# A change to a kernel

A Trainium2 kernel in raw Bass. Each change is traced through the code before it is run; then its result is given, and at the end why.

## The inputs

From the reference program:

~~~python
D_MODEL = 1024
BATCH = 1
SEQ = 256
DEPTH = 1
D_MIX = D_MODEL
EPS = 1e-6
NEG = -1e30
FORCE = 1e6
F_FLOOR = 1e-30
NSA_HEADS = 8
NSA_KV_GROUPS = 2
NSA_HD = 64
CMP_LEN = 32
CMP_STRIDE = 16
CMP_HID = 256
SEL_BLOCK = 64
SEL_TOPK = 16
SEL_QBLOCK = 32
WINDOW = 512
WIN_QBLOCK = 128
HG_HEADS = 4
HG_DK = 128
HG_DV = 128
HG_CHUNK = 64
D_FF = 2752
NSA_WIDTH = NSA_HEADS * NSA_HD
HG_WIDTH = HG_HEADS * HG_DV
KV_W = NSA_KV_GROUPS * NSA_HD
IN_SIZES = (NSA_WIDTH, KV_W, KV_W, KV_W, KV_W, KV_W, KV_W, NSA_HEADS * 3,
            HG_HEADS * HG_DK, HG_HEADS * HG_DK, HG_WIDTH, HG_WIDTH)
IN_COLS = sum(IN_SIZES)
IN_SPLITS = tuple(int(v) for v in np.cumsum(IN_SIZES)[:-1])
DEPTH_2 = 2
N_A = DEPTH_2 // 2
N_B = DEPTH_2 - N_A
PLE_DIM = 256
FOX_HEADS = 16
FOX_HEAD_DIM = D_MODEL // FOX_HEADS
FOX_IN = 3 * D_MODEL + FOX_HEADS
FOX_GATE_BIAS = 3.0
MLA_HEADS = 16
QK_NOPE_DIM = 128
QK_ROPE_DIM = 64
V_HEAD_DIM = 128
Q_LORA_RANK = 384
KV_LORA_RANK = 256
ROPE_THETA = 10000.0
def setup_inputs(seed=0):
    out = dict(first_inputs(seed))
    for name, value in second_inputs(seed + 1).items():
        if name != "x":
            out[name + "_2"] = value
    return out
def setup_inputs(seed=0):
    import zlib
    import numpy as np
    out = dict(_drawn_inputs(seed))
    spreads = {}
    factors = {'ffn1_norm': 5.764,
     'mix_norm': 4.595,
     'cmp_pos_k': 8.0,
     'cmp_pos_v': 22.148,
     'hgrn_out_norm': 7.341,
     'ffn2_norm': 8.0,
     'final_norm': 2.926,
     'ple_b_gate_2': 8.0,
     'fox_b_f_2': 44.448,
     'mla_q_norm_2': 8.0,
     'kv_norm_2': 8.0}
    for name, (base, spread) in spreads.items():
        noise = np.random.default_rng([zlib.crc32(name.encode()), seed]).standard_normal(out[name].shape)
        drawn = base * np.exp(spread * noise) if base else spread * noise
        out[name] = __import__('jax').numpy.asarray(drawn.astype(out[name].dtype))
    for name, factor in factors.items():
        out[name] = (out[name] * factor).astype(out[name].dtype)
    return out
~~~

## The kernel

This version passes the check below. Parts that the changes do not touch are left out, as marked.

~~~python
from contextlib import ExitStack
import numpy as np
import concourse.bass as bass
from concourse import mybir
F32 = mybir.dt.float32
F32R = mybir.dt.float32r
U32 = mybir.dt.uint32
ALU = mybir.AluOpType
ACTF = mybir.ActivationFunctionType
AX_X = mybir.AxisListType.X
P = 128
SEQ = 256
TB = SEQ // P
D = 1024
KD = D // P
# ... lines 16 to 19 left out
FF_TILES = 22
GU = KD * 2 * P
# ... lines 22 to 42 left out
CHUNK = 3072
RAW_SLOTS = 4
# ... lines 45 to 80 left out
        self.engine = engine
        self.seen = {}
    def wait_ge(self, sem, value):
        if value > self.seen.get(id(sem), 0):
            self.engine.wait_ge(sem, value)
            self.seen[id(sem)] = value
class Own:
    def __init__(self, line, sem):
        self.line, self.sem, self.n = line, sem, 0
# ... lines 90 to 97 left out
        self.name, self.source, self.cols, self.at = name, source, cols, at
        self.pieces = cuts if name == "mla_up" else list(zip(cuts, cuts[1:]))
        self.packed = False
        self.apart = name in ("fox_v", "hg_g") and at == 1
        self.slot = self.landed = self.pair = self.before = None
        self.hi_at = self.lo_at = None
def weight_stream(t):
# ... lines 105 to 125 left out
    chunks, first, place = [], {}, {}
    def take(name, i):
        n, _, cols = t[name].shape
# ... lines 129 to 147 left out
    for i, c in enumerate(chunks):
        c.slot = i % RAW_SLOTS
# ... lines 150 to 156 left out
        c.pair = len(paired) % 2
        c.before = paired[-2] if len(paired) >= 2 else None
        paired.append(i)
    order = [(i, j) for i in split for j in range(len(chunks[i].pieces))]
# ... lines 161 to 168 stand in the diff
            order.remove((apart, piece))
            order.insert(at + piece, (apart, piece))
    for c in chunks:
        c.hi_at, c.lo_at = ([0] * len(c.pieces) for _ in range(2))
    for n, (i, j) in enumerate(order):
        chunks[i].hi_at[j] = chunks[i].lo_at[j] = n + 1
# ... lines 175 to 177 left out
FFN = ("ffn_a", "ffn_b", "ffn_c", "ffn_d", "ffn_e", "ffn_f")
FFN_NORM = (1, 3, 4, 6, 8, 10)
# ... lines 180 to 185 stand in the diff
def build(nc, t, out):
    with ExitStack() as ctx:
        def sb(name, shape, dt=F32, on=ctx):
            return on.enter_context(nc.sbuf_tensor(name, shape, dt))
        def sem(name):
            return ctx.enter_context(nc.semaphore(name))
        pe, act, dve, pool, sp = (Line(e) for e in (nc.tensor, nc.scalar, nc.vector, nc.gpsimd, nc.sync))
        chunks, first, place = weight_stream(t)
        w_landed = [sem(f"w_landed_{i}") for i in range(RAW_SLOTS)]
        x_landed = [sem(f"x_landed_{b}") for b in range(TB)]
        gains_landed, ident_landed, const_landed, small_landed = (
            sem(n) for n in ("gains_landed", "ident_landed", "const_landed", "small_landed"))
        out_gain_landed, cmp_landed, kvq_landed, ple_landed, out_landed = (
            sem(n) for n in ("out_gain_landed", "cmp_landed", "kvq_landed", "ple_landed", "out_landed"))
        cum_out_landed, cum_in_landed = sem("cum_out_landed"), sem("cum_in_landed")
        w_hi_made, w_lo_made = sem("w_hi_made"), sem("w_lo_made")
        out_used = sem("out_used")
        acc_made, added, squared, rooted, normed, turned, xT_hi_made, xT_lo_made, x_scaled = (
# ... lines 204 to 213 stand in the diff
        xn = sb("xn", [P, TB, D])
        with ExitStack() as lent:
            lent_x = sb("lent_x", [P, 2 * KD * SEQ], on=lent)
        xT = sb("xT", [P, KD, 2, SEQ], F32R)
        xT_hi, xT_lo = xT[:, :, 0, :], xT[:, :, 1, :]
        gains = sb("gains", [P, 2 * D])
        const = sb("const", [P, N_CONST])
        sig = [sb(f"ff_silu{i}", [P, SEQ]) for i in range(2)]
        up_sum = sb("ff_up", [P, SEQ])
        with ExitStack() as lent:
            lent_h = sb("lent_h", [P, 4 * SEQ], on=lent)
        hT_hi = [sb(f"hT_hi{i}", [P, SEQ], F32R) for i in range(2)]
# ... lines 226 to 232 stand in the diff
        row_sums = sb("row_sums", [P, TB, 2])
        square_sums = sb("square_sums", [P, TB, 2])
        minus_mean = sb("minus_mean", [P, TB])
# ... lines 236 to 241 stand in the diff
            return const[0:rows, a:a + n]
        def bcast(ap, axis, shape):
            return ap.unsqueeze(axis).to_broadcast(shape)
        ident = cst("ident")
        def half_of(h):
            return slice(512 * h, 512 * (h + 1))
        def tok_of(b):
            return slice(b * P, (b + 1) * P)
        def downs_signalled(f):
            return sum(FF_TILES - n for n in HELD[:f])
        def freed(i, upto):
            c = chunks[i]
            at = c.at
            if c.name in FFN:
                f = FFN.index(c.name)
                if upto <= GU:
                    return gate_up_made, FF_TILES * f + at + 1
                if at < FF_TILES - HELD[f]:
                    return down_made, downs_signalled(f) + at + 1
                return acc_made, 4 * FFN_NORM[f]
            return {
                "hg_g": (mix_tile, 3), "nsa_a": (mix_tile, 7), "nsa_v": (mix_tile, 9),
                "hg_fq": (mix_tile, 11 + 2 * at), "hg_v": (mix_tile, 19 + 2 * at), "nsa_b": (mix_tile, 24),
                "nsa_c": (mix_tile, 26), "w_out1": (out_used, 1 + at), "w_out2": (acc_made, 8),
                "fox_f": (fox_tile, 4), "fox_v": (fox_tile, 3 + 2 * at), "fox_qk": (fox_tile, 11 + 2 * at),
                "fox_o1": (out_used, 3 + at), "fox_o2": (acc_made, 20),
                "ple0_p": (proj_made, 4), "ple0_g1": (out_used, 5 + at), "ple0_g2": (acc_made, 28),
                "kv_down1": (mla_tile, 2), "kv_down2": (mla_tile, 4), "mla_dq": (mla_tile, 6),
# ... lines 270 to 285 stand in the diff
            a, b = c.pieces[piece]
            if c.packed and b <= GU:
                units = raw[c.slot][:, a:b].rearrange("p (g u) -> p g u", u=P)[:, :, 0:64]
                return units, [w[c.pair][:, a // 2:b // 2].rearrange("p (g u) -> p g u", u=64) for w in (w_hi, w_lo)]
            if is_held(c, piece):
                return raw[c.slot][:, a:b], [w[:, c.at % 2, :] for w in (held_hi, held_lo)]
# ... lines 292 to 298 stand in the diff
            a, b = c.pieces[piece]
            act.wait_ge(w_landed[c.slot], c.landed)
            if is_held(c, piece):
                f = FFN.index(c.name)
# ... lines 303 to 313 stand in the diff
                act.wait_ge(acc_made, 4 * FFN_NORM[FFN.index(c.name) - 1])
# ... lines 315 to 321 stand in the diff
            c = chunks[i]
            dve.wait_ge(w_hi_made, c.hi_at[piece])
            src, (hi, lo) = split_views(c, piece)
            nc.vector.tensor_tensor(lo, src, hi.bitcast(F32), ALU.subtract).then_inc(w_lo_made, 1)
        def wait_split(line, i, a=0, b=CHUNK):
            c = chunks[i]
            for j, (p, q) in enumerate(c.pieces):
                if p < b and q > a:
                    line.wait_ge(w_lo_made, c.lo_at[j])
# ... lines 331 to 366 left out
        def pe_turn(n, src, pieces=range(4)):
            for p in pieces:
                b, half = piece_of(n, p)
                k0, bank = 4 * half, psum[4 + 2 * b + half]
                if n not in BY_BLOCKS:
                    pe_warm((10 if n else 12, 3, 2, 0)[p])
                pe.wait_ge(normed, 4 * n + p + 1)
                for i in range(4):
                    ins = nc.tensor.transpose(bank[:, i * P:(i + 1) * P], src[:, b, (k0 + i) * P:(k0 + i + 1) * P], ident)
                ins.then_inc(turned, 1)
        def pe_first(n, src, i, tiles):
            hi, lo = w_hi[chunks[i].pair], w_lo[chunks[i].pair]
            front, back = range(KD // 2), range(KD // 2, KD)
# ... lines 380 to 394 left out
            def products(signal=None):
                pe_turn(n, src, (0, 1, 2) if n else range(4))
                pe.wait_ge(xT_hi_made, 4 * n + front_pieces(n))
# ... lines 398 to 400 left out
                pe.wait_ge(xT_lo_made, 4 * n + front_pieces(n))
                of_low(front)
                pe.wait_ge(xT_hi_made, 4 * n + 4)
                of_high(back)
                pe.wait_ge(xT_lo_made, 4 * n + 4)
# ... lines 406 to 418 stand in the diff
        def hT_of(f, i):
            return i % 2 if i < FF_TILES - 2 or HELD[f] == 2 else 2 + i % 2
        def block_tokens(n, i, width, o, b, a_hi, a_lo):
# ... lines 422 to 426 left out
            for k in range(KD):
                pe.wait_ge(xT_hi_made, 4 * n + 2 * b + 1 + k // 4)
                c = slice(width * k, width * (k + 1))
                nc.tensor.matmul(o, a_hi[:, k, tok_of(b)], hi[:, c], start=(k == 0), stop=False)
                nc.tensor.matmul(o, a_hi[:, k, tok_of(b)], lo[:, c], start=False, stop=False)
            for k in range(KD):
                pe.wait_ge(xT_lo_made, 4 * n + 2 * b + 1 + k // 4)
                ins = nc.tensor.matmul(o, a_lo[:, k, tok_of(b)], hi[:, width * k:width * (k + 1)], start=False, stop=(k == KD - 1))
# ... lines 435 to 477 stand in the diff
                wait_split(pe, c, 0, GU)
                if i >= 3:
# ... lines 480 to 485 stand in the diff
                    feature_major(gate, hi, lo, lambda k: P * k, KD, xT_hi, xT_lo, range(KD)).then_inc(gate_up_made, 1)
                    return
                feature_major(gate, hi, lo, lambda k: 2 * P * k, KD, xT_hi, xT_lo, range(KD))
                feature_major(up, hi, lo, lambda k: 2 * P * k + P, KD, xT_hi, xT_lo, range(KD)).then_inc(gate_up_made, 1)
            def down(i, b, halves=(0, 1)):
                c, s = at + i, hT_of(f, i)
                wait_split(pe, c, GU, FF_COLS)
                pe.wait_ge(h_lo_made, FF_TILES * f + i + 1)
                r = slice(0, 64 if chunks[at + i].packed else P)
                if s >= 2:
                    hi, lo = held_hi[r, i % 2, :], held_lo[r, i % 2, :]
                else:
                    hi, lo = (w[chunks[c].pair][r, GU:FF_COLS] for w in (w_hi, w_lo))
                return [token_major(psum[2 * b + half][:, :], hi, lo, lambda j: 512 * half, 512, (0,),
# ... lines 500 to 506 stand in the diff
                    down(i - 1, 1)[1].then_inc(down_made, 1)
                elif i > held and HELD[f] > 2:
                    down(i - 1, 0)
            if HELD[f] == 2:
                down(FF_TILES - 2, 1)
                down(FF_TILES - 2, 0)
                for b in range(TB):
                    for ins in down(FF_TILES - 1, b):
                        ins.then_inc(acc_made, 1)
                return
            down(held, 1, (0,))
            for ins in down(FF_TILES - 1, 0):
                ins.then_inc(acc_made, 1)
# ... lines 520 to 524 left out
        def pe_out(names, a_hi, a_lo, k_tiles, per, signal=None, banks=(0, 1, 2, 3), by_blocks=False, begun=False,
# ... lines 526 to 531 left out
            for c, b in turns:
                i = todo[c]
                wait_split(pe, i)
                ks = list(range(c * per, min(c * per + per, k_tiles)))
# ... lines 536 to 557 left out
        def act_squares(n, src, mean, blocks=range(TB)):
# ... lines 559 to 580 left out
        def act_turn(n, pieces=range(4)):
            for p in pieces:
                hi, _, got = turned_views(n, p)
# ... lines 584 to 588 left out
        def behind_ffn(f):
# ... lines 590 to 594 left out
            late = {"ffn_d": 1, "ffn_f": 1}.get(FFN[f], 2)
            return [(nxt, 0), (nxt, 1)], [(nxt + 1, j) for j in range(late)]
        def act_ffn(f, aside=lambda: None, later=lambda: None):
            at, n0 = first[FFN[f]], FF_TILES * f
            def activate(i):
                s, z = i % 2, hT_of(f, i)
                gate = ff_banks(f, i)[0]
                r = slice(0, 64 if chunks[at + i].packed else P)
                if by_two_sums(f, i):
                    act.wait_ge(gate_summed, summed_tiles(f, i))
                    gate = sig[s][:, :]
                else:
                    act.wait_ge(gate_up_made, n0 + i + 1)
                if i >= 2:
                    act.wait_ge(h_lo_made, n0 + i - 1)
                nc.scalar.activation(sig[s][r, :], gate[r, :], ACTF.Silu).then_inc(silu_made, 1)
                act.wait_ge(h_made, n0 + i + 1)
                if z >= 2:
                    if f:
                        act.wait_ge(acc_made, 4 * FFN_NORM[f - 1])
# ... lines 615 to 625 stand in the diff
                split_hi(at + i + 1, 2)
                if i == 2:
# ... lines 628 to 638 stand in the diff
            for i, piece in late:
                split_hi(i, piece)
        def act_split(i, a=0, b=None):
            for piece in range(a, len(chunks[i].pieces) if b is None else b):
                split_hi(i, piece)
# ... lines 644 to 705 left out
        def dve_rms_blocks(n, apply, squares=lambda: None, second=lambda: None, scale=0.5, low_first=False):
            for b in range(TB):
                if b and low_first:
                    dve_lows(n, 0)
                dve_add(n, b, scale)
                if b and not low_first:
                    dve_lows(n, 0)
                elif not b:
                    squares()
                dve_mean(n, b, RMS_EPS)
                if b:
                    second()
                for half in range(2):
                    apply(n, b, half_of(half))
            dve_lows(n, 1)
# ... lines 721 to 723 left out
        def dve_ffn(f, aside=lambda: None, later=lambda: None):
            at, n0 = first[FFN[f]], FF_TILES * f
            def activate(i):
                s, z = i % 2, hT_of(f, i)
                gate, up = ff_banks(f, i)
                if by_two_sums(f, i):
                    dve.wait_ge(gate_up_made, n0 + i + 1)
                    nc.vector.tensor_reduce(sig[s][:, :], gate.rearrange("p (two s) -> p s two", two=2), AX_X, ALU.add).then_inc(gate_summed, 1)
                    m = dve_own.step(nc.vector.tensor_reduce(up_sum[:, :], up.rearrange("p (two s) -> p s two", two=2), AX_X, ALU.add))
                    dve_own.wait(m)
                    up = up_sum[:, :]
                dve.wait_ge(silu_made, n0 + i + 1)
                r = slice(0, 64 if chunks[at + i].packed else P)
                up = gate[64:P, :] if chunks[at + i].packed else up
                nc.vector.tensor_tensor(sig[s][r, :], sig[s][r, :], up, ALU.mult).then_inc(h_made, 1)
# ... lines 739 to 749 stand in the diff
                split_lo(at + i + 1, 2)
                if i == 2:
# ... lines 752 to 765 stand in the diff
                split_lo(i, piece)
# ... lines 767 to 771 left out
        var_made = sem("var_made")
        mix_tile, nsa_copied, hv_copied, gate_sig_made, gate_made_hg = (
            sem(n) for n in ("mix_tile", "nsa_copied", "hv_copied", "gate_sig_made", "hg_gate_made"))
        lb_diff_made, lb_exp_made, fk_sig_made, q_sig_made, q_made, floor_made, logs_made = (
            sem(n) for n in ("lb_diff_made", "lb_exp_made", "fk_sig_made", "q_sig_made", "q_made", "floor_made", "logs_made"))
        gates_sig_made, gates_made = sem("gates_sig_made"), sem("gates_made")
# ... lines 778 to 792 left out
        with ExitStack() as scope:
# ... lines 794 to 804 left out
            with ExitStack() as lent:
                mix_ahead = mt("ahead", [P, 2, GU], F32R, lent)
# ... lines 807 to 847 left out
        def pe_mixer():
# ... lines 849 to 901 left out
            def scores(k):
                qt, rows, _ = nsa_rows(k)
# ... lines 904 to 914 left out
            def values(h):
                g, p = h // 4, pT[h % 2]
                _, _, rows = nsa_rows(h)
# ... lines 918 to 1011 left out
        def act_mixer():
# ... lines 1013 to 1095 left out
            def value_hi(h):
                _, _, rows = nsa_rows(h)
# ... lines 1098 to 1103 left out
            def copy_cross(u):
                h, _ = units[u]
# ... lines 1106 to 1122 left out
            for k in range(STEPS + 2):
# ... lines 1124 to 1142 left out
                elif k == 4:
                    decays(3)
                elif k == STEPS:
# ... lines 1146 to 1151 stand in the diff
            dve.wait_ge(small_landed, 16)
            nc.vector.tensor_tensor(lb_diff, lb, lb, ALU.subtract).then_inc(lb_diff_made, 1)
# ... lines 1154 to 1162 left out
        def dve_mixer():
# ... lines 1164 to 1234 left out
            def right(h):
# ... lines 1236 to 1238 left out
                for l in range(8):
                    dst, src = runs(m[:, l, :], l)[:, :, 1, :], runs(v, l)[:, :, 1, :]
                    ins = nc.vector.tensor_tensor(dst, dst, src, ALU.mult)
                ins.then_inc(right_made, 1)
            def left(h):
                m, v = decayed[h], hk[:, h, :]
                dve.wait_ge(decays_made, h + 1)
                for l in range(8):
                    dst, src = runs(m[:, l, :], l)[:, :, 0, :], runs(v, l)[:, :, 0, :]
# ... lines 1248 to 1290 left out
            def value_lo(h):
                _, _, rows = nsa_rows(h)
# ... lines 1293 to 1323 left out
            for k in range(STEPS + 2):
# ... lines 1325 to 1356 left out
                    gated_weights(k)
                if k == 1:
# ... lines 1359 to 1364 stand in the diff
            def left(h):
                m, v = decayed[h], hk[:, h, :]
                pool.wait_ge(decays_made, h + 1)
                for l in range(8):
                    dst, src = runs(m[:, l, :], l)[:, :, 0, :], runs(v, l)[:, :, 0, :]
# ... lines 1370 to 1431 left out
        with ExitStack() as scope:
# ... lines 1433 to 1438 left out
            with ExitStack() as lent:
                fox_ahead = sb("fox_ahead", [P, 2, GU], F32R, lent)
# ... lines 1441 to 1452 left out
        def pe_fox():
# ... lines 1454 to 1502 left out
            def turn_pair(p):
                for j in range(2):
                    pe_turn_weights(fox_s[(2 * p + j) % 3], 2 * p + j)
            for p in range(N_PAIRS):
# ... lines 1507 to 1510 left out
                    pair_values(p - 1)
                if p + 1 < N_PAIRS:
# ... lines 1513 to 1518 stand in the diff
                    pe.wait_ge(fox_qk_made, 2 * N_PAIRS)
                elif (c, b) == (0, 1):
                    turn_pair(N_PAIRS - 1)
# ... lines 1522 to 1525 left out
        def act_first_values(i, b, tile):
            act.wait_ge(fox_tile, tile)
            nc.scalar.activation(xn[:, b, i * SEQ:(i + 1) * SEQ], psum[2 * b + i][:, 0:SEQ], ACTF.Copy).then_inc(fox_v_made, 1)
        def act_fox():
# ... lines 1530 to 1557 left out
            for p in range(N_PAIRS + 1):
# ... lines 1559 to 1571 left out
                if p >= 1:
                    act.wait_ge(att_valued, 2 * p)
                    nc.scalar.activation(fox_hi[:, p - 1, :], pair_bank(p - 1), ACTF.Copy).then_inc(att_hi, 2)
                if p + 1 < N_PAIRS:
                    act_split(first["fox_qk"] + p + 2, 2, 4)
# ... lines 1577 to 1582 stand in the diff
            dve_own.wait(dve_own.step(nc.vector.scalar_tensor_tensor(z_f[:, :], z_f[:, :], 0.0, spare[:, :], ALU.min, ALU.subtract)))
            dve.wait_ge(ones_made, 1)
# ... lines 1585 to 1601 left out
            for p in range(N_PAIRS + 1):
# ... lines 1603 to 1613 left out
                if p >= 1:
                    dve.wait_ge(att_hi, 2 * p)
                    nc.vector.tensor_tensor(fox_lo[:, p - 1, :], pair_bank(p - 1), fox_hi[:, p - 1, :].bitcast(F32),
                                            ALU.subtract).then_inc(att_lo, 2)
                if p + 1 < N_PAIRS:
                    dve_split(first["fox_qk"] + p + 2, 2, 4)
# ... lines 1620 to 1625 stand in the diff
            for h in range(FOX_H):
# ... lines 1627 to 1631 left out
        mla_tile, mla_copied, rope_made, k_rope_made = (sem(n) for n in ("mla_tile", "mla_copied", "rope_made", "k_rope_made"))
        lat_squared, lat_mean, lat_rooted, lat_made, lat_turned, lat_hi, lat_lo = (
            sem(n) for n in ("lat_squared", "lat_mean", "lat_rooted", "lat_made", "lat_turned", "lat_hi", "lat_lo"))
# ... lines 1635 to 1685 left out
        def pe_mla():
# ... lines 1687 to 1689 left out
            def turn_latent(j):
                n, _, _, _, bank = lat_views(j)
# ... lines 1692 to 1752 left out
            for h in range(MLA_H - 1):
# ... lines 1754 to 1760 left out
                if h % 2 == 0:
                    if p:
                        project_values(p, 0)
                        project_values(p, 1)
# ... lines 1765 to 1770 stand in the diff
                    pe.wait_ge(mla_copied, 3 * MLA_H - 2)
                elif c < 2 and (c, b) != (0, 0):
# ... lines 1773 to 1780 left out
        def act_latents(js):
            for j in js:
                src, dst, _, tile = latents[j]
# ... lines 1784 to 1786 left out
        def act_turned_latents(js):
            for j in js:
                _, hi, _, got, _ = lat_views(j)
                act.wait_ge(lat_turned, j + 1)
                nc.scalar.activation(hi, got, ACTF.Copy).then_inc(lat_hi, 1)
        def act_mla():
# ... lines 1793 to 1840 left out
            for i in range(3, 5):
# ... lines 1842 to 1847 stand in the diff
                nc.vector.tensor_scalar(lat_stat[:, j, 1:2], lat_stat[:, j, 0:1], 1.0 / latents[j][0].shape[-1], RMS_EPS,
                                        ALU.mult, ALU.add).then_inc(lat_mean, 1)
            for j in js:
                src, dst, gain, _ = latents[j]
                dve.wait_ge(lat_rooted, j + 1)
                dve.wait_ge(kvq_landed, 32)
                nc.vector.scalar_tensor_tensor(dst, src, lat_stat[:, j, 1:2], gain, ALU.mult, ALU.mult).then_inc(lat_made, 1)
        def dve_turned_latents(js):
            for j in js:
                _, hi, lo, got, _ = lat_views(j)
                dve.wait_ge(lat_hi, j + 1)
                nc.vector.tensor_tensor(lo, got, hi.bitcast(F32), ALU.subtract).then_inc(lat_lo, 1)
        def dve_mla():
# ... lines 1861 to 1910 left out
            for i in range(3, 5):
# ... lines 1912 to 1917 stand in the diff
                pool.wait_ge(lat_mean, j + 1)
                nc.gpsimd.tensor_tensor(rs, rs, expo[:, 0:1], ALU.pow).then_inc(lat_rooted, 1)
        proj_made, proj_kept, pT_hi_made, pT_lo_made, gate_made, gated = (
            sem(n) for n in ("proj_made", "proj_kept", "pT_hi_made", "pT_lo_made", "ple_gate_made", "ple_gated"))
        bias_hi_made, bias_lo_made = sem("ple_bias_hi_made"), sem("ple_bias_lo_made")
# ... lines 1923 to 1997 left out
            nc.vector.tensor_tensor(e["lo"][:, :, :], e["pT"][:, :, :], e["hi"][:, :, :].bitcast(F32), ALU.subtract).then_inc(pT_lo_made, 1)
# ... lines 1999 to 2017 left out
        def dve_ple_add(layer, n, b, halves=range(2)):
            e = ple[layer]
            for half in halves:
                c = half_of(half)
                dve.wait_ge(gate_made, 4 * layer + 2 * b + half + 1)
# ... lines 2023 to 2028 left out
        def sp_program():
            def load(i):
                c = chunks[i]
                left = i - RAW_SLOTS
                if left >= 0:
# ... lines 2034 to 2039 stand in the diff
                for i in range(a, b):
                    load(i)
            def load_gains(n):
                sp.wait_ge(normed, 4 * n)
                nc.sync.dma_start(gains[:, 0:2 * D], t["gains"][n:n + 1, :].to_broadcast([P, 2 * D])).then_inc(gains_landed, 16)
            nc.sync.dma_start(const[:, 0:P], t["const"][:, 0:P]).then_inc(ident_landed, 16)
            for b in range(TB):
                nc.sync.dma_start(x[:, b, :], t["x"][tok_of(b), :]).then_inc(x_landed[b], 16)
            nc.sync.dma_start(gains[:, 0:D], t["gains"][0:1, 0:D].to_broadcast([P, D])).then_inc(gains_landed, 16)
# ... lines 2049 to 2069 left out
            sp.wait_ge(neg_made, 1)
            nc.sync.dma_start(t["cum_scratch"], spare[:, :]).then_inc(cum_out_landed, 16)
            sp.wait_ge(cum_out_landed, 16)
            nc.sync.dma_start(k_cum[:, :], t["cum_scratch"].rearrange("h s -> (h s)").unsqueeze(0).to_broadcast(
                [P, FOX_H * SEQ])).then_inc(cum_in_landed, 16)
# ... lines 2075 to 2081 stand in the diff
            load_gains(7)
            loads(first["ple0_p"] + RAW_SLOTS + 2, first["ffn_e"] + RAW_SLOTS)
# ... lines 2084 to 2091 left out
            nc.sync.dma_start(ple[1]["z"][:, 0, :], t["gains"][15:16, 0:D].to_broadcast([P, D])).then_inc(ple_landed, 16)
# ... lines 2093 to 2114 left out
        def act_program():
# ... lines 2116 to 2129 left out
            act_turn(2, (0, 1))
            act_squares(2, x, False, (1,))
# ... lines 2132 to 2138 stand in the diff
            act_ffn(2, lambda: act_scale(3))
            act_squares(4, x, True, (0,))
# ... lines 2141 to 2148 left out
            act_squares(5, x, True, (1,))
            act_turn(5, (2, 3))
# ... lines 2151 to 2156 stand in the diff
            act_turn(7, (0, 1))
            act_ple_sigmoid(0, 1, (1,))
# ... lines 2159 to 2177 left out
        def dve_program():
            to_xn = lambda n, b, c: dve_rms_apply(n, b, c, xn)
            in_place = lambda n, b, c: dve_rms_apply(n, b, c, x)
# ... lines 2181 to 2193 left out
            dve_ffn(0, dve_lower_bound)
            dve_rms_blocks(1, to_xn, lambda: dve_split(place["hg_g", 1], 1), lambda: None)
# ... lines 2196 to 2203 stand in the diff
                if b:
                    dve_lows(4, 0)
# ... lines 2206 to 2213 left out
            dve_norm_blocks(5, add_fox)
            dve_lows(5, 1)
# ... lines 2216 to 2221 stand in the diff
            dve_norm_blocks(8, lambda b: add_block(8, b), rest_of(4))
            dve_split(first["mla_dq"], 0, 1)
# ... lines 2224 to 2263 left out
def ffn_chunks(w_gu, w_down):
# ... lines 2265 to 2270 left out
    down = np.concatenate([w_down, np.zeros((pad, D), np.float32)], 0).reshape(FF_TILES, P, D)
# ... lines 2272 to 2278 left out
def layouts(a):
# ... lines 2280 to 2290 left out
    nq, kc, vc, ks, vs, kw, vw, gl, hq, hf, hi, hg = (w[:, e - s:e] for e, s in zip(ends, sizes))
# ... lines 2292 to 2332 left out
    down = a["kv_w_down_2"]
    half = ROPE // 2
# ... lines 2335 to 2362 left out
~~~

## The check

Each version is built for the chip and then run in the instruction-level simulator with its race detector on. The run must end, and the outputs must be finite and agree with the reference within bounds. A version can fail by a data race, a semaphore race, a deadlock, NaN or inf, wrong values, a read of memory that it has not written, or a refusal by the build. The simulator fills memory that was never written with NaN and refuses most reads of bytes that still belong to an earlier tile.

## Change 1, to the kernel above

~~~diff
--- before.py
+++ after.py
@@ -161,8 +161,13 @@
     for name in FFN:
         at = first[name]
         down = (at, len(chunks[at].pieces) - 1)
-        order.remove(down)
-        order.insert(order.index((at + 1, 1)) + 1, down)
+        if FFN_INPUT[FFN.index(name)] not in BY_FIRST_BLOCK:
+            order.remove(down)
+            order.insert(order.index((at + 1, 1)) + 1, down)
+            continue
+        for i in (at, at + 1):
+            order.remove((i, 2))
+            order.insert(order.index((at + 2, 1)) + 1 + i - at, (i, 2))
     for apart, behind in ((place["hg_g", 1], first["nsa_a"]), (place["fox_v", 1], place["fox_f", 0])):
         at = order.index((behind, 0))
         for piece in range(2):
@@ -180,6 +185,7 @@
 BY_BLOCKS = (1, 2, 3, 4, 5, 6, 7, 8, 9, 10)
 FFN_INPUT = (0, 2, 3, 5, 7, 9)
 BY_FIRST_BLOCK = (2, 3, 5, 7, 9)
+TURNED_EARLY = (2, 5, 7, 9)
 PLE_NORM = (6, 10)
 PROJECTED = (0, 1, 6, 7)
 N_TURNED = 11
@@ -204,10 +210,13 @@
             sem(n) for n in ("acc_made", "added", "squared", "rooted", "normed", "turned", "xT_hi_made", "xT_lo_made",
                              "x_scaled"))
         minus_half_made, mean_made = sem("minus_half_made"), sem("mean_made")
-        gate_up_made, gate_summed, silu_made, h_made, h_hi_made, h_lo_made, down_made = (
-            sem(n) for n in ("gate_up_made", "gate_summed", "silu_made", "h_made", "h_hi_made", "h_lo_made", "down_made"))
+        gate_up_made, gate_summed, silu_made, h_made, h_turned, h_hi_made, h_lo_made, down_made = (
+            sem(n) for n in ("gate_up_made", "gate_summed", "silu_made", "h_made", "h_turned", "h_hi_made", "h_lo_made", "down_made"))
         act_own, dve_own = Own(act, sem("act_own")), Own(dve, sem("dve_own"))
-        raw = [sb(f"w_raw{i}", [P, CHUNK]) for i in range(RAW_SLOTS)]
+        with ExitStack() as lent:
+            raw_lo = sb("w_raw_lo", [P, RAW_SLOTS, CHUNK], F32R, lent)
+        raw_slots = sb("w_raw", [P, RAW_SLOTS, CHUNK])
+        raw = [raw_slots[:, i, :] for i in range(RAW_SLOTS)]
         w_hi = [sb(f"w_hi{i}", [P, CHUNK], F32R) for i in range(2)]
         w_lo = [sb(f"w_lo{i}", [P, CHUNK], F32R) for i in range(2)]
         x = sb("x", [P, TB, D])
@@ -226,7 +235,8 @@
         hT_lo = [sb(f"hT_lo{i}", [P, SEQ], F32R) for i in range(2)]
         with ExitStack() as held:
             sb("held_below", [P, HELD_AT // 4], on=held)
-            held_hi, held_lo = (sb(f"held_w_{n}", [P, 2, D], F32R, held) for n in ("hi", "lo"))
+            held_w = sb("held_w", [P, 2, 2 * D], F32R, held)
+            held_hi, held_lo = (held_w[:, n, :].rearrange("p (i d) -> p i d", i=2) for n in range(2))
             sb("held_between", [P, 776], on=held)
             hT_hi += [sb(f"held_hT_hi{i}", [P, SEQ], F32R, held) for i in range(2)]
             hT_lo += [sb(f"held_hT_lo{i}", [P, SEQ], F32R, held) for i in range(2)]
@@ -236,6 +246,8 @@
         rstd = sb("rstd", [P, TB])
         expo = sb("minus_half", [P, 1])
         small = sb("small", [P, 64])
+        with ExitStack() as lent:
+            third_ahead = sb("third_ahead", [P, 2, GU], F32R, lent)
         psum = [ctx.enter_context(nc.psum_tensor(f"bank{i}", [P, 512], F32)) for i in range(8)]
         def cst(name, rows=P):
             a, n = CONST_COLS[name]
@@ -270,16 +282,19 @@
                 "mla_up": (mla_tile, 13 + 7 * at), "mla_o1": (out_used, 7 + at), "mla_o2": (acc_made, 36),
                 "ple1_p": (proj_made, 8), "ple1_g1": (out_used, 12 + at), "ple1_g2": (acc_made, 44),
             }[c.name]
+        def in_pair(c):
+            return c.name in FFN and FFN_INPUT[FFN.index(c.name)] in BY_FIRST_BLOCK and c.at < 2
+        def pair_at(f, i):
+            return i if first[FFN[f]] % RAW_SLOTS < RAW_SLOTS - 1 else 1 - i
         def is_held(c, piece):
             return c.name in FFN and HELD[FFN.index(c.name)] > 2 and c.at >= FF_TILES - 2 and c.pieces[piece][0] >= GU
         def is_ahead(c, piece):
-            return c.name in ("ffn_b", "ffn_d", "ffn_e", "ffn_f") and c.at == 0 and c.pieces[piece][1] <= GU
-        def ahead_views(c):
-            if c.name == "ffn_b":
-                return [mix_ahead[:, i, :] for i in range(2)]
-            if c.name == "ffn_d":
-                return [fox_ahead[:, i, :] for i in range(2)]
-            return [w.rearrange("p i d -> p (i d)") for w in (held_hi, held_lo)]
+            return in_pair(c) and c.pieces[piece][1] <= GU
+        def pair_hi(f):
+            return {"ffn_b": mix_ahead, "ffn_c": third_ahead, "ffn_d": fox_ahead}[FFN[f]] if f < 4 else held_w
+        def pair_lo(f):
+            slots = sorted(chunks[first[FFN[f]] + i].slot for i in range(2))
+            return raw_lo[:, slots[0]:slots[1] + 1:slots[1] - slots[0], 0:GU]
         def apart_views(c):
             return [w.rearrange("p k s -> p (k s)") for w in ((oT_hi, oT_lo) if c.name == "hg_g" else (fox_hi, fox_lo))]
         def split_views(c, piece):
@@ -292,7 +307,8 @@
             if c.apart:
                 return raw[c.slot][:, a:b], [w[:, a:b] for w in apart_views(c)]
             if is_ahead(c, piece):
-                return raw[c.slot][:, a:b], [w[:, a:b] for w in ahead_views(c)]
+                f = FFN.index(c.name)
+                return raw[c.slot][:, a:b], [w[:, pair_at(f, c.at), a:b] for w in (pair_hi(f), pair_lo(f))]
             return raw[c.slot][:, a:b], [w[c.pair][:, a:b] for w in (w_hi, w_lo)]
         def split_hi(i, piece):
             c = chunks[i]
@@ -303,11 +319,13 @@
                 if f:
                     act.wait_ge(acc_made, 4 * FFN_NORM[f - 1])
                 if FFN_INPUT[f] in BY_FIRST_BLOCK:
-                    act.wait_ge(gate_up_made, FF_TILES * f + 1)
+                    act.wait_ge(gate_up_made, FF_TILES * f + 2)
             elif is_ahead(c, piece) and c.name == "ffn_b":
                 act.wait_ge(scored, HEADS)
                 act.wait_ge(away_made, HG)
                 act.wait_ge(gram_made, 2 * STEPS)
+            elif is_ahead(c, piece) and c.name == "ffn_c":
+                act.wait_ge(acc_made, 8)
             elif is_ahead(c, piece) and c.name == "ffn_d":
                 act.wait_ge(key_bias_made, FOX_H)
             elif is_ahead(c, piece):
@@ -315,7 +333,10 @@
                 if c.name == "ffn_f":
                     act.wait_ge(att_valued, A0 + MLA_H)
             elif c.before is not None:
-                act.wait_ge(*freed(c.before, b))
+                before = c.before
+                if b <= GU and in_pair(chunks[before]):
+                    before = chunks[before].before
+                act.wait_ge(*freed(before, b))
             src, (hi, _) = split_views(c, piece)
             nc.scalar.activation(hi, src, ACTF.Copy).then_inc(w_hi_made, 1)
         def split_lo(i, piece):
@@ -406,13 +427,13 @@
                 return of_low(back, signal)
             return products
         def by_two_sums(f, i):
-            return i < FF_TILES - 1 and (i > 0 or FFN_INPUT[f] in BY_FIRST_BLOCK)
+            return (2 if FFN_INPUT[f] in BY_FIRST_BLOCK else 1) <= i < FF_TILES - 1
         def summed_tiles(f, i):
             return sum(by_two_sums(g, j) for g in range(f + 1) for j in range(FF_TILES) if g < f or j <= i)
         def ff_banks(f, i):
             by_block = FFN_INPUT[f] in BY_FIRST_BLOCK
             if i == 0:
-                return (psum[0][:, :], psum[1][:, :]) if by_block else (psum[2][:, 0:SEQ], psum[3][:, SEQ:2 * SEQ])
+                return psum[2][:, 0:SEQ], psum[3][:, SEQ:2 * SEQ]
             at = 4 + 2 * ((i + by_block) % 2)
             width = SEQ if i == FF_TILES - 1 else 2 * SEQ
             return psum[at][:, 0:width], psum[at + 1][:, 0:width]
@@ -435,43 +456,33 @@
             return ins
         def pe_ffn(f, n, src):
             at = first[FFN[f]]
-            def first_products(b, j, ks):
-                if is_ahead(chunks[at], 0):
-                    hi, lo = ahead_views(chunks[at])
-                else:
-                    hi, lo = w_hi[chunks[at].pair], w_lo[chunks[at].pair]
-                wait_split(pe, at, 0, GU)
-                o = ff_banks(f, 0)[j]
-                both = o.rearrange("p (two s) -> p two s", two=2)[:, :, tok_of(b)]
-                for k in ks:
-                    pe.wait_ge(xT_lo_made, 4 * n + 2 * b + 1 + k // 4)
-                    w = slice((2 * k + j) * P, (2 * k + j + 1) * P)
-                    if k:
-                        nc.tensor.matmul(o[:, tok_of(b)], lo[:, w], xT[:, k, 0, tok_of(b)], start=False, stop=False)
-                    ins = nc.tensor.matmul(both, hi[:, w], xT[:, k, :, tok_of(b)], start=(k == 0), stop=(k == KD - 1))
-                    if k == 0:
-                        nc.tensor.matmul(o[:, tok_of(b)], lo[:, w], xT[:, k, 0, tok_of(b)], start=False, stop=False)
+            def first_pair(b):
+                hi, lo = pair_hi(f), pair_lo(f)
+                o = psum[b][:, :].rearrange("p (two u) -> p two u", two=2)
+                for half in range(2):
+                    ks = range(4 * half, 4 * half + 4)
+                    for i in range(2):
+                        wait_split(pe, at + i, 0, GU // 2 * (half + 1))
+                    unit = lambda k: slice(2 * P * k, 2 * P * (k + 1))
+                    pe.wait_ge(xT_hi_made, 4 * n + 2 * b + 1 + half)
+                    for k in ks:
+                        nc.tensor.matmul(o, xT_hi[:, k, tok_of(b)], hi[:, :, unit(k)], start=(k == 0), stop=False)
+                        nc.tensor.matmul(o, xT_hi[:, k, tok_of(b)], lo[:, :, unit(k)], start=False, stop=False)
+                    pe.wait_ge(xT_lo_made, 4 * n + 2 * b + 1 + half)
+                    for k in ks:
+                        ins = nc.tensor.matmul(o, xT_lo[:, k, tok_of(b)], hi[:, :, unit(k)], start=False, stop=(k == KD - 1))
                 return ins
+            def turn_pair():
+                for b in range(TB):
+                    pe.wait_ge(h_made, FF_TILES * f + b + 1)
+                    for i in range(2):
+                        ins = nc.tensor.transpose(psum[4 + i][:, tok_of(b)],
+                                                  sig[b][:, pair_at(f, i) * P:(pair_at(f, i) + 1) * P], ident)
+                ins.then_inc(h_turned, 1)
             def gate_up(i):
                 c = at + i
                 hi, lo = w_hi[chunks[c].pair], w_lo[chunks[c].pair]
                 gate, up = ff_banks(f, i)
-                if i == 0 and n in BY_FIRST_BLOCK:
-                    if n not in (2, 7):
-                        pe_turn(n, src, (0, 1))
-                    front, back = range(KD // 2), range(KD // 2, KD)
-                    first_products(0, 0, range(KD))
-                    first_products(0, 1, front)
-                    if n == 7:
-                        pe.wait_ge(gate_made, 4)
-                        for _ in range(6):
-                            nc.tensor.matmul(psum[3][:, 0:P], ident, ident, start=True, stop=True)
-                    pe_turn(n, src, (2,))
-                    first_products(0, 1, back)
-                    pe_turn(n, src, (3,))
-                    first_products(1, 0, range(KD))
-                    first_products(1, 1, range(KD)).then_inc(gate_up_made, 1)
-                    return
                 if i == 0:
                     pe_first(n, src, c, (gate, up))().then_inc(gate_up_made, 1)
                     return
@@ -480,6 +491,8 @@
                     pe.wait_ge(h_made, FF_TILES * f + i - 1)
                 if i < FF_TILES - 1:
                     feature_major_twice(gate, hi, lo, lambda k: 2 * P * k)
+                    if i == 2 and n in BY_FIRST_BLOCK:
+                        turn_pair()
                     feature_major_twice(up, hi, lo, lambda k: 2 * P * k + P).then_inc(gate_up_made, 1)
                     return
                 if chunks[c].packed:
@@ -500,7 +513,18 @@
                                     lambda k: hT_hi[s][r, :], lambda k: hT_lo[s][r, :], b, i == 0, i == FF_TILES - 1)
                         for half in halves]
             held = FF_TILES - HELD[f]
-            for i in range(FF_TILES):
+            if n in BY_FIRST_BLOCK:
+                if n not in TURNED_EARLY:
+                    pe_turn(n, src, (0, 1))
+                first_pair(0).then_inc(gate_up_made, 1)
+                pe_turn(n, src, (2, 3))
+                first_pair(1).then_inc(gate_up_made, 1)
+                gate_up(2)
+                down(0, 0)
+                down(0, 1)[1].then_inc(down_made, 1)
+                down(1, 0)
+                down(1, 1)[1].then_inc(down_made, 1)
+            for i in range(3 if n in BY_FIRST_BLOCK else 0, FF_TILES):
                 gate_up(i)
                 if 1 <= i <= held:
                     down(i - 1, 0)
@@ -615,11 +639,26 @@
                 elif i >= 2:
                     act.wait_ge(*freed(at + i - 2, FF_COLS))
                 nc.scalar.activation(hT_hi[z][r, :], sig[s][r, :], ACTF.Copy).then_inc(h_hi_made, 1)
+            def silu_of_block(b):
+                act.wait_ge(gate_up_made, n0 + b + 1)
+                nc.scalar.activation(sig[b].rearrange("p (two u) -> p two u", two=2),
+                                     psum[b][:, :].rearrange("p (two u) -> p two u", two=2)[:, :, 0:P], ACTF.Silu).then_inc(silu_made, 1)
             early, late = behind_ffn(f)
-            for i in range(FF_TILES - 1):
-                if i or FFN[f] != "ffn_c":
-                    split_hi(at + i + 1, 0)
-                    split_hi(at + i + 1, 1)
+            pair = FFN_INPUT[f] in BY_FIRST_BLOCK
+            if pair:
+                silu_of_block(0)
+                split_hi(at + 2, 0)
+                split_hi(at + 2, 1)
+                silu_of_block(1)
+                split_hi(at, 2)
+                split_hi(at + 1, 2)
+                act.wait_ge(h_turned, sum(n in BY_FIRST_BLOCK for n in FFN_INPUT[:f + 1]))
+                for i in range(2):
+                    nc.scalar.activation(hT_hi[i][:, :], psum[4 + i][:, 0:SEQ], ACTF.Copy).then_inc(h_hi_made, 1)
+                split_hi(at + 2, 2)
+            for i in range(2 if pair else 0, FF_TILES - 1):
+                split_hi(at + i + 1, 0)
+                split_hi(at + i + 1, 1)
                 if i == 0:
                     split_hi(at, len(chunks[at].pieces) - 1)
                 activate(i)
@@ -628,11 +667,6 @@
                     aside()
                 if i == 11:
                     later()
-            if FFN[f] == "ffn_b":
-                activate(FF_TILES - 1)
-                for i, piece in early:
-                    split_hi(i, piece)
-                return
             for i, piece in early:
                 split_hi(i, piece)
             activate(FF_TILES - 1)
@@ -739,11 +773,28 @@
                 dve.wait_ge(h_hi_made, n0 + i + 1)
                 nc.vector.tensor_tensor(hT_lo[z][r, :], sig[s][r, :], hT_hi[z][r, :].bitcast(F32),
                                         ALU.subtract).then_inc(h_lo_made, 1)
+            def up_of_block(b):
+                view = sig[b].rearrange("p (two u) -> p two u", two=2)
+                dve.wait_ge(silu_made, n0 + b + 1)
+                nc.vector.tensor_tensor(view, view, psum[b][:, :].rearrange("p (two u) -> p two u", two=2)[:, :, P:2 * P],
+                                        ALU.mult).then_inc(h_made, 1)
             early, late = behind_ffn(f)
-            for i in range(FF_TILES - 1):
-                if i or FFN[f] != "ffn_c":
-                    split_lo(at + i + 1, 0)
-                    split_lo(at + i + 1, 1)
+            pair = FFN_INPUT[f] in BY_FIRST_BLOCK
+            if pair:
+                up_of_block(0)
+                split_lo(at + 2, 0)
+                split_lo(at + 2, 1)
+                up_of_block(1)
+                split_lo(at, 2)
+                split_lo(at + 1, 2)
+                for i in range(2):
+                    dve.wait_ge(h_hi_made, n0 + i + 1)
+                    nc.vector.tensor_tensor(hT_lo[i][:, :], psum[4 + i][:, 0:SEQ], hT_hi[i][:, :].bitcast(F32),
+                                            ALU.subtract).then_inc(h_lo_made, 1)
+                split_lo(at + 2, 2)
+            for i in range(2 if pair else 0, FF_TILES - 1):
+                split_lo(at + i + 1, 0)
+                split_lo(at + i + 1, 1)
                 if i == 0:
                     split_lo(at, len(chunks[at].pieces) - 1)
                 activate(i)
@@ -752,14 +803,10 @@
                     aside()
                 if i == 11:
                     later()
-            if FFN[f] == "ffn_b":
-                activate(FF_TILES - 1)
-                split_lo(*early[0])
-                return
             for i, piece in early:
                 split_lo(i, piece)
             activate(FF_TILES - 1)
-            for i, piece in late[:{"ffn_a": 3, "ffn_c": 1, "ffn_e": 1}.get(FFN[f], len(late))]:
+            for i, piece in late[:{"ffn_a": 3, "ffn_b": 1, "ffn_c": 1, "ffn_e": 1}.get(FFN[f], len(late))]:
                 split_lo(i, piece)
         def dve_split(i, a=0, b=None):
             for piece in range(a, len(chunks[i].pieces) if b is None else b):
@@ -1146,6 +1193,7 @@
                     act_split(first["w_out1"] + 1, 1)
             act_split(first["w_out2"])
             act_split(first["ffn_b"], 0, 2)
+            act_split(first["ffn_b"] + 1, 0, 2)
         lb = small[:, 0:HG]
         lb_diff, lb_soft, lb_val, lb_rest = (lbt[:, i * HG:(i + 1) * HG] for i in range(4))
         def dve_lower_bound():
@@ -1359,6 +1407,7 @@
                     away(2)
             dve_split(first["w_out2"])
             dve_split(first["ffn_b"], 0, 2)
+            dve_split(first["ffn_b"] + 1, 0, 2)
         def pool_mixer():
             pool.wait_ge(mix_tile, 4)
             nc.gpsimd.memset(blocks[:, :, :, GROUPS * NB:N_CMP], 0.0).then_inc(pads_zeroed, 1)
@@ -1513,6 +1562,8 @@
                     project(p + 1, 1)
                     turn_pair(p)
             def rest(c, b, half):
+                if (c, b, half) == (2, 1, 1):
+                    pe_turn(5, x, (0, 1))
                 if half:
                     return
                 if (c, b) == (0, 0):
@@ -1577,6 +1628,7 @@
                     copy_projected(p + 1, 1)
             act_split(first["fox_o2"])
             act_split(first["ffn_d"], 0, 2)
+            act_split(first["ffn_d"] + 1, 0, 2)
         def dve_fox():
             dve_split(place["fox_v", 2])
             dve.wait_ge(log_made, 1)
@@ -1620,6 +1672,7 @@
             dve_split(first["fox_o1"] + 1, 1)
             dve_split(first["fox_o2"])
             dve_split(first["ffn_d"], 0, 2)
+            dve_split(first["ffn_d"] + 1, 0, 2)
         def pool_fox():
             nc.gpsimd.memset(ones[:, :], 1.0).then_inc(ones_made, 1)
             pool.wait_ge(const_landed, 16)
@@ -1765,6 +1818,8 @@
                     if p + 1 < MLA_H // 2:
                         project_keys(p + 1)
             def rest(c, b, half):
+                if (c, b, half) == (5, 1, 1):
+                    pe_turn(9, x, (0, 1))
                 if half:
                     return
                 if (c, b) == (0, 0):
@@ -1842,6 +1897,7 @@
                 act_split(first["mla_o1"] + i)
             act_split(first["mla_o2"])
             act_split(first["ffn_f"], 0, 2)
+            act_split(first["ffn_f"] + 1, 0, 2)
         def dve_latents(js):
             for j in js:
                 dve.wait_ge(lat_squared, j + 1)
@@ -1912,6 +1968,7 @@
                 dve_split(first["mla_o1"] + i)
             dve_split(first["mla_o2"])
             dve_split(first["ffn_f"], 0, 2)
+            dve_split(first["ffn_f"] + 1, 0, 2)
         def pool_mla():
             for j in range(2 * TB):
                 rs = lat_stat[:, j, 1:2]
@@ -2034,6 +2091,8 @@
                     if chunks[left].name == "cmp_w1":
                         sp.wait_ge(hid_tile, chunks[left].at + 1)
                     else:
+                        if in_pair(chunks[left]):
+                            sp.wait_ge(gate_up_made, FF_TILES * FFN.index(chunks[left].name) + 2)
                         wait_split(sp, left)
                 nc.sync.dma_start(raw[c.slot][:, 0:c.cols], c.source).then_inc(w_landed[c.slot], 16)
             def loads(a, b):
@@ -2075,7 +2134,7 @@
             loads(place["fox_v", 3] + RAW_SLOTS, first["ffn_d"] + RAW_SLOTS)
             loads(first["ffn_d"] + RAW_SLOTS, first["ffn_d"] + RAW_SLOTS + 2)
             load_gains(6)
-            sp.wait_ge(gate_up_made, FF_TILES * 3 + 1)
+            sp.wait_ge(gate_up_made, FF_TILES * 3 + 2)
             nc.sync.dma_start(ple[0]["pT"][:, :, :], t["pT"][0, :, :, :]).then_inc(ple_landed, 16)
             nc.sync.dma_start(ple[0]["z"][:, 0, :], t["gains"][14:15, 0:D].to_broadcast([P, D])).then_inc(ple_landed, 16)
             loads(first["ffn_d"] + RAW_SLOTS + 2, first["ple0_p"] + RAW_SLOTS + 2)
@@ -2132,7 +2191,6 @@
             act_turn(2, (2, 3))
             act_ffn(1)
             act_squares(3, x, False, (0,))
-            act_split(first["ffn_c"] + 1, 0, 2)
             act_turn(3, (0, 1))
             act_squares(3, x, False, (1,))
             act_turn(3, (2, 3))
@@ -2151,6 +2209,7 @@
             act_ffn(3, lambda: act_scale(5), lambda: act_ple_input(0))
             act_ple_gate(0)
             act_split(first["ffn_e"], 0, 2)
+            act_split(first["ffn_e"] + 1, 0, 2)
             act_ple_sigmoid(0, 0)
             act_squares(7, x, True, (0,))
             act_ple_sigmoid(0, 1, (0,))
@@ -2196,8 +2255,7 @@
             dve_mixer()
             dve_rms_blocks(2, to_xn, scale=1.0, low_first=True)
             dve_ffn(1)
-            dve_rms_blocks(3, in_place, lambda: dve_split(first["ffn_c"], 1, 2), lambda: dve_split(first["ffn_c"] + 1, 0, 1))
-            dve_split(first["ffn_c"] + 1, 1, 2)
+            dve_rms_blocks(3, in_place, lambda: dve_split(first["ffn_c"] + 1, 1, 2))
             dve_ffn(2)
             def add_and_lows(b):
                 add_block(4, b)
@@ -2216,6 +2274,7 @@
             dve_ffn(3, later=lambda: dve_ple_input(0))
             dve_ple_gate(0)
             dve_split(first["ffn_e"], 0, 2)
+            dve_split(first["ffn_e"] + 1, 0, 2)
             dve_norm_blocks(7, lambda b: add_gated(0, 7, b))
             dve_lows(7, 1)
             dve_ffn(4)
~~~

### Trace

1. Hunks in order.
- `order`: for block-first FFNs, pieces (at,2), (at+1,2) move behind (at+2,1).
- `TURNED_EARLY`, semaphore `h_turned`.
- `raw` becomes one tensor `w_raw`, aliased by `raw_lo` (F32R, lent).
- `held_w` [P,2,2D] replaces the two held tensors; `third_ahead` is lent at the end of the allocations.
- `in_pair`, `pair_at`, `pair_hi`, `pair_lo`; ahead pieces: hi into `pair_hi`, lo into `raw_lo`.
- `split_hi` waits: `gate_up_made` +2, `acc_made` 8 for ffn_c, `before` skips a pair chunk.
- `by_two_sums` starts at 2; `ff_banks(f,0)` is fixed.
- PE: `first_pair` (psum[b]), `turn_pair` (psum[4], psum[5]), new prologue.
- ACT and DVE: pair prologue; ffn_b special endings removed.
- Mixer, fox, mla, ple: split of chunk at+1 pieces 0,1; early `pe_turn(5)`, `pe_turn(9)`.
- SP: `gate_up_made` wait before reloading a pair slot.

2. Does `raw_lo` alias `raw` exactly? It is allocated, freed, and `w_raw` of the same shape follows, so the addresses match if the allocator reuses the freed range. `split_lo` writes `raw_lo[slot, a:b]` from `raw[slot][a:b]` in place. `pair_lo` sorts slots: for slots s, s+1 index i is chunk i; for slots 3, 0 sorted is (0,3), and `pair_at` gives 1-i, so chunk 0 maps to index 1, slot 3. Each chunk writes its own slot. ACT's read of src precedes it through `dve.wait_ge(w_hi_made, c.hi_at[piece])`.

3. Name crossing in the slot. After `raw_lo[slot,0:GU]` is written, `split_hi(at,2)` reads `raw[slot][GU:]` under `w_raw`; those bytes are disjoint and still come from the DMA. The next load rewrites 0:cols under `w_raw` after `gate_up_made` 22f+2 (both `first_pair` calls finished) and `wait_split(sp, left)`. PE reads `raw_lo` only where DVE wrote it under that name. This closes if ownership is tracked per byte.

4. Operands of `first_pair`. Moving operand `hi[:, :, unit(k)]` is [128,2,256], output [128,2,256] is 512 fp32, one bank. The step between slots is 3072 or 9216 elements, within 16 bits. `start=(k==0)` falls on the first matmul only. `held_w` [P,2,2048] matches GU = 2048. Transposes are fp32 128×128 into psum[4+i].

5. Counts. `gate_up_made`: two from `first_pair`, then i = 2..21, 22 per FFN. `silu_made`, `h_made`, `h_hi_made`, `h_lo_made`: two in the prologue plus 20. `down_made`: tiles 0 and 1 in the prologue, tile 2 onward in the loop. `h_turned`: 1..5 for f = 1..5, matching the sum. Totals unchanged.

6. PSUM banks in the prologue. For i = 2, `at = 4 + 2*((2+1)%2) = 6`: gate psum[6], up psum[7]; `turn_pair` uses 4 and 5. `pe_turn(n,(2,3))` used banks 6, 7 (b = 1); `first_pair(1)` waits `xT_lo_made` 4n+4, so they are drained. Banks 4, 5 were drained at 4n+2. `down(0,0)` writes psum[0], [1] after `h_lo_made` 22f+1, which follows `h_turned`, which follows `h_made` 22f+2, so the silu and up reads are complete. `gate_up(3)` writes psum[4], [5]: `down(1,·)` waited `h_lo_made` 22f+2 first, covering both ACT and DVE reads. ACT copy of psum[5] and DVE subtract of psum[4] are different banks; same-bank pairs are ordered by `h_hi_made`.

7. Does `first_pair` overwrite psum[0], [1] while the previous residual add reads them? `first_pair(0)` writes psum[0] after `xT_hi_made` 4n+1, behind block 0's add. `first_pair(1)` writes psum[1], block 0's second half, later still. Ordered through the norm chain.

8. `sig[b]` reuse. In `activate(2)` DVE reduces into `sig[0]` after `gate_up_made` 22f+3; the transposes reading `sig` completed by `h_turned`, which DVE inherits through `h_hi_made`. `silu_of_block(0)` writes `sig[0]` after `gate_up_made` 22f+1, downstream of the previous FFN's `acc_made`. The `hT_hi[i]` copies sit behind the same chain.

9. Split order against `order`. ACT: (at,0),(at,1),(at+1,0),(at+1,1), then (at+2,0),(at+2,1),(at,2),(at+1,2),(at+2,2). The inserts put (at,2) at index(at+2,1)+1 and (at+1,2) at +2, which agrees. DVE prologue is the same.

10. ffn_b's ending. ACT now runs `early` = (c,0),(c,1), activate, `late` = (c+1,0),(c+1,1). DVE runs `early`, activate, `late[:1]`, then (c+1,1) in `squares`. Orders agree. But `split_hi` for ffn_c ahead pieces waits `act.wait_ge(acc_made, 8)`. 8 is `w_out2` (norm 2), already met before ffn_b, so `early` before `activate(21)` does not block on ffn_b's own `acc_made` 12.

11. Deadlock at `split_hi(at+2,0)`. `before` is chunk at (in pair, b ≤ GU), so it becomes the chunk two earlier, freed long ago. This relies on pair chunks staying in `paired`; the passing code's ffn_b ahead piece 2 already used `c.pair`. `split_hi(at+3,0)` skips at+1 likewise. `split_hi(at+2,2)` waits `down_made` for tile 0, which needs `h_lo_made` 22f+1, issued on DVE before `split_lo(at+2,2)`. `down(1,·)` needs 22f+2, also before. `split_hi(at,2)` waits on an earlier chunk. No cycle. PE `gate_up(2)` needs (at+2,0..1), split after `silu_of_block(0)`, which needs only `first_pair(0)`.

12. SP and slot availability. Chunk at+1 must land before the FFN: it reuses the slot of chunk at-3, needing its split. For ffn_d, `loads(..., first["ffn_d"]+RAW_SLOTS)` covers it. Load at+4 now waits `gate_up_made` 22f+2; any `load_gains` queued behind it for norm n would deadlock. At ffn_d `load_gains(6)` follows and waits `normed` 24, as before; the other SP lines are left out.

13. `third_ahead`. 16 KiB lent after `small`, aliasing whatever is allocated next, apparently the mixer scope tensors, dead after `acc_made` 8. Later scopes (fox) rewrite those bytes after ffn_c's first pair. If a persistent tensor (for example a ple or fox constant) lies there and is loaded early, it is clobbered; those lines are left out. The space is lent, so the total does not grow.

14. `held_w` for ffn_e and ffn_f: written after `acc_made` of the previous FFN, overwritten by held pieces after `gate_up_made` 22f+2. The size equals the two former tensors. The held range aliases other live tensors exactly as before.

15. Early `pe_turn(5)` at `(2,1,1)` of the fox `pe_out` writes psum[4], [5] after `normed` 21, 22, which need block 0's two `acc_made`. It must precede only block 1's last half. The last pair's attention banks are consumed before c = 2 products read `fox_lo`. Whether `rest` runs with `half` = 1 at that point, and the block order, is in lines left out; the `if half: return` shows the call exists. The removed n = 7 wait `pe.wait_ge(gate_made, 4)` guarded psum[3] warm-up writes that are gone; `pe_turn(7,(2,3))` waits `normed` 31, behind the gated add of block 1.

16. Weighing. No printed line shows a certain fault. The riskiest new access is the in-place write of `raw_lo` over the `w_raw` slot, closed by `sp.wait_ge(gate_up_made, ... + 2)` before the reload and by `w_hi_made`. Remaining risks: build refusal of the two aliased names, `third_ahead` overlap, unseen SP order. The forecast is a pass.

Verdict before the run: it passes the check (chance of passing: 62 in 100).

### Result

The version passed the check. It also gave the right result on a Trainium2 chip.

## Why change 1 passed

A near version failed with a data race:

~~~text
PsumBankConflict: PSUM bank conflict (core 0): DVE READ(bank4) and the earlier Activation READ(bank4) both use PSUM bank 4, partitions 0-31, and nothing orders them: the earlier instruction is Activation instruction #356 and engine DVE is only synchronized with Activation instructions through #355.
Prior Instruction I-11527 : ACT Activation out=[dt.float32r@hT_hi1_set:[[256, 128], [1, 256]]] in=[dt.float32@bank4_set+256:[[512, 128], [1, 256]], 0, 1, 0] func=ActivationFunctionType.Copy  update:S[h_hi_made]++1
[cut]
~~~

From that version to this one:

~~~diff
--- before.py
+++ after.py
@@ -477,5 +477,5 @@
                     pe.wait_ge(h_made, FF_TILES * f + b + 1)
                     for i in range(2):
-                        ins = nc.tensor.transpose(psum[4][:, i * SEQ + b * P:i * SEQ + (b + 1) * P],
+                        ins = nc.tensor.transpose(psum[4 + i][:, tok_of(b)],
                                                   sig[b][:, pair_at(f, i) * P:(pair_at(f, i) + 1) * P], ident)
                 ins.then_inc(h_turned, 1)
@@ -655,5 +655,5 @@
                 act.wait_ge(h_turned, sum(n in BY_FIRST_BLOCK for n in FFN_INPUT[:f + 1]))
                 for i in range(2):
-                    nc.scalar.activation(hT_hi[i][:, :], psum[4][:, i * SEQ:(i + 1) * SEQ], ACTF.Copy).then_inc(h_hi_made, 1)
+                    nc.scalar.activation(hT_hi[i][:, :], psum[4 + i][:, 0:SEQ], ACTF.Copy).then_inc(h_hi_made, 1)
                 split_hi(at + 2, 2)
             for i in range(2 if pair else 0, FF_TILES - 1):
@@ -790,5 +790,5 @@
                 for i in range(2):
                     dve.wait_ge(h_hi_made, n0 + i + 1)
-                    nc.vector.tensor_tensor(hT_lo[i][:, :], psum[4][:, i * SEQ:(i + 1) * SEQ], hT_hi[i][:, :].bitcast(F32),
+                    nc.vector.tensor_tensor(hT_lo[i][:, :], psum[4 + i][:, 0:SEQ], hT_hi[i][:, :].bitcast(F32),
                                             ALU.subtract).then_inc(h_lo_made, 1)
                 split_lo(at + 2, 2)
~~~

The weakest new place is the evacuation after `turn_pair`. ScalarE copies tile i into `hT_hi[i]`. VectorE then reads the same PSUM region for `hT_lo[i]`, waiting only `dve.wait_ge(h_hi_made, n0 + i + 1)`. For i = 0 that wait covers ScalarE's first copy only, so VectorE's first subtract can overlap ScalarE's second copy.

The rule comes from the Trainium skill, "PSUM — Partial Sum Buffer": two engines on one bank and quadrant at once collide, reads against reads and disjoint columns included.

The near version packed both tiles into `psum[4][:, i * SEQ:(i + 1) * SEQ]`. Its message names `I-11527`, the copy into `hT_hi1_set` from `bank4_set+256`, which is i = 1 with SEQ = 256. VectorE was synchronized through #355 and the copy is #356. The VectorE read is likely the i = 0 subtract into `hT_lo[0]`. Message and page agree.

This version uses `psum[4 + i]` in the transpose, the copy and the subtract. The unordered pair now touches bank 5 on ScalarE and bank 4 on VectorE, and each same-bank pair is ordered by `h_hi_made`. The near version on a chip: not run. The page reports an error status and wrong reads for such an overlap. This version was right on a chip.

The trace in hindsight. Step 6 decided it: "ACT copy of psum[5] and DVE subtract of psum[4] are different banks; same-bank pairs are ordered by `h_hi_made`". Step 16 ranked the `raw_lo` write as riskiest, while the near version broke at step 6's banks.

Steps 2 and 3 assumed the allocator reuses the freed range. Steps 10 to 15 rested partly on left-out lines: the meaning of `acc_made` 8, the building of `paired`, the SP order, what `third_ahead` and `held_w` alias, and the calls of `rest`. The pass and the right chip result settle the build of the aliased names, the `third_ahead` overlap and the SP order for these inputs.

To carry over. When ScalarE and then VectorE read a series of PSUM tiles with a wait per tile, check whether VectorE's read of tile i can overlap ScalarE's read of tile i + 1. If it can, the two tiles must not share a bank and quadrant, even at disjoint columns.
